# A change to a kernel

A Trainium2 kernel in raw Bass. Each change is traced through the code before it is run; then its result is given, and at the end why.

## The inputs

From the reference program:

~~~python
D_MODEL = 1024
BATCH = 1
SEQ = 1024
DEPTH = 1
HEAD_DIM = 64
SSM_WIDTH = 3 * D_MODEL // 8
FFT_WIDTH = D_MODEL // 4
ATT_WIDTH = D_MODEL - SSM_WIDTH - FFT_WIDTH
SSM_GROUP = 16
SSM_GROUPS = SSM_WIDTH // SSM_GROUP
SSM_STATE = 64
FFT_HEADS = FFT_WIDTH // HEAD_DIM
N_Q_HEADS = ATT_WIDTH // HEAD_DIM
N_KV_HEADS = 2
GQA_GROUP = N_Q_HEADS // N_KV_HEADS
KV_WIDTH = N_KV_HEADS * HEAD_DIM
IN_WIDTH = SSM_WIDTH + FFT_WIDTH + ATT_WIDTH + 2 * KV_WIDTH
WINDOW = 128
BLOCK = 128
KV_SPAN = 3 * BLOCK
D_FF = ((8 * D_MODEL // 3 + 255) // 256) * 256
DT_MIN = 1e-3
DT_MAX = 1e-1
RMS_EPS = 1e-6
NEG_INF = -1e30
N_BRANCHES = 4
BRANCH_WIDTH = D_MODEL // N_BRANCHES
LRU_CONV = 4
LRU_BLOCKS = 8
LRU_BLOCK = BRANCH_WIDTH // LRU_BLOCKS
LRU_C = 8.0
POOL_WINDOWS = (2, 4, 8, 16)
POOL_GROUP = BRANCH_WIDTH // len(POOL_WINDOWS)
HGRN_HEADS = 4
HGRN_DK = BRANCH_WIDTH // HGRN_HEADS
HGRN_DV = BRANCH_WIDTH // HGRN_HEADS
HGRN_CHUNK = 64
SCONV_WIDTH = 3
D_FF_2 = 4 * D_MODEL
def setup_inputs(seed=0):
    out = dict(first_inputs(seed))
    for name, value in second_inputs(seed + 1).items():
        if name != "x":
            out[name + "_2"] = value
    return out
def setup_inputs(seed=0):
    import zlib
    import numpy as np
    out = dict(_drawn_inputs(seed))
    spreads = {}
    factors = {'lam_re': 200.0,
     'conv_b': 8.0,
     'lru_b_a_2': 64.0,
     'lru_b_x_2': 30.236,
     'hgrn_norm_2': 14.111,
     'lam_im': 64.0,
     'log_dt': 45.984,
     'b_re': 45.0,
     'b_im': 46.184,
     'c_re': 44.528,
     'c_im': 43.184,
     'lru_conv_b_2': 4.29,
     'pool_scale_2': 3.91}
    for name, (base, spread) in spreads.items():
        noise = np.random.default_rng([zlib.crc32(name.encode()), seed]).standard_normal(out[name].shape)
        drawn = base * np.exp(spread * noise) if base else spread * noise
        out[name] = jnp.asarray(drawn.astype(out[name].dtype))
    for name, factor in factors.items():
        out[name] = (out[name] * factor).astype(out[name].dtype)
    return out
~~~

## The kernel

This version passes the check below. Parts that the changes do not touch are left out, as marked.

~~~python
import math
from contextlib import ExitStack
import numpy as np
import concourse.bass as bass
from concourse import mybir
F32 = mybir.dt.float32
F32R = mybir.dt.float32r
U8 = mybir.dt.uint8
ALU = mybir.AluOpType
ACT = mybir.ActivationFunctionType
AX = mybir.AxisListType
P = 128
T = 1024
D = 1024
NK = 8
EPS = 1e-6
# ... lines 17 to 22 stand in the diff
PI_LO = 3.1415925
HALF = [slice(0, 512), slice(512, T)]
class Marks:
# ... lines 26 to 30 left out
        self.of = {}
        self.fences = {}
        self.engine = None
# ... lines 34 to 39 left out
        self.engine = engine
# ... lines 41 to 52 left out
    def mark(self, name, *key):
        return self.up(1, name, key)
    def dmark(self, name, *key):
        return self.up(16, name, key)
    def done(self, name, *key):
        if self.known:
            return self.sem(name), self.value[(name, *key)]
        return self.sem(name), 0
    def step(self, name):
        assert self.of.setdefault(name, self.engine) == self.engine, name
        self.count[name] = self.count.get(name, 0) + 1
        return self.sem(name), 1
# ... lines 65 to 72 left out
        self.engine = engine
        self.met = {}
    def wait_ge(self, sem, value):
        if self.met.get(sem.name, 0) < value:
            self.met[sem.name] = value
            self.engine.wait_ge(sem, value)
class Dry:
    def matmul(self, *a, **k):
        return self
    transpose = activation = tensor_tensor = tensor_scalar = scalar_tensor_tensor = tensor_copy = matmul
    tensor_reduce = tensor_tensor_scan = reciprocal = memset = copy_predicated = dma_start = wait_ge = then_inc = matmul
PARAM_COLS = {}
def _cols(names):
    at = 0
# ... lines 87 to 137 left out
        self.t, self.kind, self.i, self.n, self.half, self.bank, self.free = t, kind, i, n, half, bank, free
        self.chunk = self.pos = self.j = 0
EVAC_ON_DVE = ("f1d", "f2d")
class Plan:
    def __init__(self):
        self.seq = []
        self.tiles = []
# ... lines 145 to 151 left out
    def put(self, *step):
        self.seq.append(step)
        self.had.add(step)
    def load(self):
# ... lines 156 to 237 left out
def plan_kernel():
    p = Plan()
    def ada(j, n0):
# ... lines 241 to 247 left out
    def tables():
        p.put("tab_load")
        yield
        for k in range(6):
            p.put("tab", k)
            yield
        for b0 in range(0, NG, GB):
            p.put("tab_v", b0)
            yield
            p.put("tab_w", b0)
            yield
            p.put("tab_vst", b0)
            p.put("tab_k", b0)
            yield
            p.put("tab_wst", b0)
# ... lines 263 to 275 stand in the diff
            yield from g
    def first_norm():
        p.put("x_load")
        g0 = chained(ada(0, 0), ada(1, 8))
# ... lines 280 to 284 left out
        for _ in range(3):
            p.load()
# ... lines 287 to 295 left out
    tab = tables()
# ... lines 297 to 388 left out
        for pr in range(2):
# ... lines 390 to 619 left out
def build(nc, t):
    ctx = ExitStack()
    with ctx:
        def sb(name, shape, dt=F32, c=ctx, side=None):
            return c.enter_context(nc.sbuf_tensor(name, list(shape), dt, side=side))
        PSB = [ctx.enter_context(nc.psum_tensor(f"ps{i}", [P, 512], F32)) for i in range(4)]
        PSS = ctx.enter_context(nc.psum_tensor("pss", [P, 2, 512], F32))
        PSC = [ctx.enter_context(nc.psum_tensor(f"pc{i}", [P, 512], F32)) for i in range(2)]
        par = sb("par", [P, NPAR])
        ident = sb("ident", [P, P])
# ... lines 630 to 632 left out
        r8 = sb("r8", [P, NG])
        halfpi = sb("halfpi", [P, 1])
        A = sb("act", [P, 2, NK, T], F32R)
        wraw = sb("wraw", [P, 3, 1024])
        whl = sb("whl", [P, 3, 2, 1024], F32R)
        rcol = sb("rcol", [P, 4])
        cp = ExitStack()
        new = lambda name, *shape: sb(name, list(shape), c=cp, side="right")
# ... lines 641 to 652 stand in the diff
        X0 = sb("x0", [P, NK, T], c=c0)
        tmp0 = [sb(f"tmp{b}", [P, 512], c=c0) for b in range(4)]
        c0.close()
# ... lines 656 to 674 left out
        new = lambda name, *shape: sb(name, list(shape), c=c2, side="right")
# ... lines 676 to 741 left out
        msk = sb("msk", [P, 8, 128], U8, c=c6)
# ... lines 743 to 756 left out
        def col(name, i=0, n=1):
            at = PARAM_COLS[name][0] + i
# ... lines 759 to 762 left out
        SHIFT = {0: gm(0), 1: gm(3), 2: None, 4: None}
        SRC = {0: X0, 1: Y[1], 2: Y[2], 4: Y[4]}
        TMP = {0: [b[:, :] for b in tmp0], **tmp}
# ... lines 766 to 770 left out
        tiles = plan.tiles
        chunk_of = {"f1d": ffn_chunks(22), "f2d": ffn_chunks(32)}
        last_up = {"f1": 21, "f2": 31}
        S = Marks(lambda name: ctx.enter_context(nc.semaphore(name)))
        done, mark, dmark, step, last = S.done, S.mark, S.dmark, S.step, S.last
# ... lines 776 to 817 left out
        def tensor(pe):
# ... lines 819 to 827 left out
            def mm(i):
# ... lines 829 to 834 left out
                if down:
                    c0, k = chunk_of[g.kind][g.chunk]
                    src, cols, ks = H[g.kind[:2]], [(g.pos * k + e) * 128 for e in range(k)], [c0 + e for e in range(k)]
                else:
                    src, cols, ks = A, [128 * k for k in range(8)], list(range(8))
# ... lines 840 to 865 left out
            def ada(j, k, n, free):
# ... lines 867 to 871 left out
                for i in range(8):
                    if j < 2:
                        m = pe.matmul(PSS[:, j, i:i + 1], ring[:, i * 128:i * 128 + 128], col("c", k),
                                      start=k == 0 and i == 0, stop=k == 7, skip_group_check=True)
                    else:
# ... lines 877 to 901 stand in the diff
                w.wait_ge(*done("d_lw", b))
                w.wait_ge(*done("d_ul", 7))
# ... lines 904 to 906 left out
                else:
                    w.wait_ge(*done("tabA", "wt", NG - GB, 0))
                    w.wait_ge(*done("tabA", "ko", NG - GB))
                for i in range(2):
                    for g in range(NB):
                        for d in range(2):
                            m = pe.matmul(PSC[i][64 * d:64 * d + 64, g * 128:g * 128 + 128],
# ... lines 914 to 947 left out
            def att_score(u):
# ... lines 949 to 953 left out
                for g in range(2):
                    pr = slice(64 * g, 64 * g + 64)
# ... lines 956 to 1079 left out
            def hg_sc(tl, lv, h):
# ... lines 1081 to 1086 left out
                pr = slice(64 * h, 64 * h + 64)
# ... lines 1088 to 1147 left out
            steps = {"start": start, "mm": mm, "x_sq": x_sq, "x_rstd": x_rstd, "ada": ada, "tab_k": tab_k,
# ... lines 1149 to 1155 left out
        def vector(v):
            S.begin("DVE")
            w = Waits(v)
            def tt(out, a, b, op):
                return v.tensor_tensor(out, a, b, op)
            def ts(out, a, s1, op0, s2=None, op1=None):
                return v.tensor_scalar(out, a, s1, s2, op0, op1) if op1 is not None else v.tensor_scalar(out, a, s1, None, op0)
# ... lines 1163 to 1170 left out
            def ada(j, k, n, free):
# ... lines 1172 to 1178 left out
            def ada_out(j):
                mj, gj = mod[:, 8 * j:8 * j + 8], gmod[:, j, :]
                if j < 2:
                    w.wait_ge(*done("ada", j, 7))
# ... lines 1183 to 1185 left out
                if j in (1, 4):
                    ts(gj, mj, 1.0, ALU.add).then_inc(*step("adaD"))
# ... lines 1188 to 1201 left out
            def apply(s, half):
                rb, src, c, tm, shift = rb_bank(s, half), SRC[s], HALF[half], TMP[s], SHIFT[s]
# ... lines 1204 to 1212 left out
                for j in range(9):
                    if j < 8:
# ... lines 1215 to 1222 left out
                        stt(tm[j % nt], src[:, j, c], PRE[s](j), rb, ALU.mult, ALU.mult).then_inc(*mark("apD", "t", s, half, j))
                    if j:
                        i = j - 1
                        if shift is not None:
                            w.wait_ge(*done("apA", s, half, i))
                            stt(A[:, 1, i, c], tm[i % nt], shift(i), A[:, 0, i, c].bitcast(F32), ALU.add,
                                ALU.subtract).then_inc(*mark("apD", s, half, i))
                        elif i % 2 == 0:
                            w.wait_ge(*done("apA", s, half, i))
                            tt(A[:, 1, i, c], tm[i % nt], A[:, 0, i, c].bitcast(F32), ALU.subtract).then_inc(
# ... lines 1233 to 1239 stand in the diff
            def tab(k):
                if k == 0:
                    w.wait_ge(*done("tabA", "dt"))
                    tt(ar, re, dt, ALU.mult).then_inc(*mark("tabD", "ar"))
                    chain(tt(ai, im, dt, ALU.mult))
                    chain(ts(n_, ai, 1.0 / TWO_PI, ALU.mult, MAGIC, ALU.add))
                    chain(ts(n_, n_, MAGIC, ALU.subtract))
# ... lines 1247 to 1250 left out
                elif k == 1:
                    ts(q1, r_, PI_LO, ALU.min, -PI_LO, ALU.max).then_inc(*mark("tabD", "q1"))
                    w.wait_ge(*done("tabA", "q2"))
# ... lines 1254 to 1265 stand in the diff
                    chain(tt(sn, sn, mag, ALU.mult))
                    chain(tt(q1, re, re, ALU.mult))
                    chain(tt(q2, im, im, ALU.mult))
# ... lines 1269 to 1276 left out
                    chain(tt(q1, q1, q2, ALU.subtract))
                    chain(tt(q1, q1, den, ALU.mult))
                elif k == 3:
                    bc = lambda a: a.unsqueeze(2).broadcast_to([P, NG, 16])
                    bb = [Bt[:, i, :, :] for i in range(2)]
                    s16 = [R[:, 1488 + 384 * i:1872 + 384 * i].rearrange("p (g c) -> p g c", c=16) for i in range(3)]
                    chain(tt(s16[0], bb[0], bc(n_), ALU.mult))
                    chain(tt(s16[1], bb[1], bc(q1), ALU.mult))
                    chain(tt(s16[0], s16[0], s16[1], ALU.subtract))
                    chain(tt(s16[1], bb[0], bc(q1), ALU.mult))
                    chain(tt(s16[2], bb[1], bc(n_), ALU.mult))
# ... lines 1288 to 1316 stand in the diff
                tt(t0, sr, pi, ALU.mult).then_inc(*step("tabD"))
                chain(tt(t1, si, pr, ALU.mult))
                if neg:
                    m = stt(d_im, t0, -1.0, t1, ALU.mult, ALU.subtract)
                else:
                    m = tt(d_im, t0, t1, ALU.add)
                m.then_inc(*mark("tabD", name, b0))
                w.wait_ge(*last("tabD"))
# ... lines 1325 to 1339 stand in the diff
                at = 1536 * b
                ph, co, si = (R[:, at + 512 * i:at + 512 * i + 512].rearrange("p (g k) -> p g k", k=128) for i in range(3))
                if n == 0:
                    for e in range(2):
                        w.wait_ge(*done(f"d_vs{e}", NG - 2 * GB + e * GB))
                    w.wait_ge(*done("d_ws", NG - GB))
                    w.wait_ge(*done("d_ks", NG - 1))
                    w.wait_ge(*done("tab", "ko", NG - GB))
                    w.wait_ge(*done("tabA", "ko", NG - GB))
                if n >= 4:
                    w.wait_ge(*done(f"d_cs{b}", n - 4))
                chain(tt(ph, q1[:, gs].unsqueeze(2).broadcast_to([P, 4, 128]),
# ... lines 1352 to 1361 stand in the diff
                w.wait_ge(*done("tabA", "r8"))
                tables_made()
                if b:
                    w.wait_ge(*done("ssmD", "h2", b - 1))
# ... lines 1366 to 1372 stand in the diff
                x = [PSC[i][:, :].rearrange("p (g k) -> p g k", k=128) for i in range(2)]
                cs_, sn_ = Cb[:, 0, :, :], Cb[:, 1, :, :]
# ... lines 1375 to 1381 left out
                tt(h1, h1, t1, ALU.subtract).then_inc(*mark("ssmD", "h1", b))
            def ssm_scan(b):
                for i in (1, 0):
                    src, dst = (q[:, i, :, :].rearrange("p g k -> p (g k)") for q in (Hb, Mt))
                    w.wait_ge(*(done("ssmD", "h1", b) if i else done("ssmP", "rot", b)))
                    v.tensor_tensor_scan(dst, Rb[:, :, :].rearrange("p g k -> p (g k)"), src, 0.0, ALU.mult,
# ... lines 1388 to 1652 left out
            def hg_st(tl, n):
# ... lines 1654 to 1658 left out
                for h in range(2):
                    pr = c_ = slice(64 * h, 64 * h + 64)
# ... lines 1661 to 1699 left out
            def pool(tl, k):
# ... lines 1701 to 1723 left out
                else:
# ... lines 1725 to 1727 left out
                    tt(s4, s4, x, ALU.subtract).then_inc(*mark("poolD", "d", tl))
                    for half in range(2):
                        w.wait_ge(*done("pool", tl, half))
                        ts(s2[:, HALF[half]], PSC[half][:, :], col("pscale", tl), ALU.mult).then_inc(
# ... lines 1732 to 1746 left out
            def merge(n, half):
# ... lines 1748 to 1756 left out
                if k == 0:
                    tt(M[:, j, c], sgn[:, c], PSC[half][:, :], ALU.mult).then_inc(*mark("mgD", "p", n, half))
                else:
                    tt(sgn[:, c], sgn[:, c], PSC[half][:, :], ALU.mult).then_inc(*mark("mgD", "p", n, half))
                    w.wait_ge(*last("mgD"))
                    tt(M[:, j, c], M[:, j, c], sgn[:, c], ALU.add).then_inc(*mark("mgD", "m", n, half))
            def m_split(half, j):
                if j % 4 != 3:
                    w.wait_ge(*done("msA", half, j))
                    tt(A[:, 1, j, HALF[half]], M[:, j, HALF[half]], A[:, 0, j, HALF[half]].bitcast(F32),
                       ALU.subtract).then_inc(*mark("msD", half, j))
            def fence(k, pe_too):
# ... lines 1769 to 1775 stand in the diff
                     "f1_init": f1_init, "h1_gate": h1_gate, "h1_val": h1_val, "h2": h2, "b2_init": b2_init,
                     "hg_init": hg_init, "hg_f": hg_f, "hg_lv": hg_lv, "hg_sc": hg_sc, "hg_e": hg_e, "hg_st": hg_st,
                     "hg_out": hg_out, "lru": lru, "pool": pool, "sconv": sconv, "merge": merge, "m_split": m_split,
                     "fence": fence}
            for kind, *args in plan.seq:
                if kind in steps:
                    steps[kind](*args)
        def scalar(a):
            S.begin("ACT")
            w = Waits(a)
            def av(out, in_, func, bias=None, scale=1.0, accum=None):
                kw = {"scale": scale}
                if bias is not None:
                    kw["bias"] = bias
                if accum is not None:
                    kw["accum_out"] = accum
                return a.activation(out, in_, func, **kw)
            def start():
                a.dma_start(par[:, :], t["par"]).then_inc(*dmark("d_par"))
                a.dma_start(ident[:, :], t["ident"]).then_inc(*dmark("d_ident"))
# ... lines 1796 to 1817 left out
            def apply(s, half):
                c, tm, shift = HALF[half], TMP[s], SHIFT[s]
# ... lines 1820 to 1884 left out
            def chain(m):
                m.then_inc(*step("tabA"))
                w.wait_ge(*last("tabA"))
            def sincos(co, si, ph, key):
                av(co, ph, ACT.Abs).then_inc(*step("tabA"))
                chain(av(si, ph, ACT.Sin, scale=TURN))
                w.wait_ge(*done("ones", "halfpi"))
                av(co, co, ACT.Sin, bias=halfpi[:, 0:1], scale=-TURN).then_inc(*mark("tabA", *key))
            def tab(k):
                dt, ar, ai, n_, r_, mag, cs, sn, den, q1, q2, psi = (tw[:, i, :] for i in range(12))
                if k == 0:
                    w.wait_ge(*done("d_tab", "dI"))
                    av(dt, sp4[:, 2, :], ACT.Exp).then_inc(*mark("tabA", "dt"))
                elif k == 1:
                    w.wait_ge(*done("tabD", "ar"))
                    av(mag, ar, ACT.Exp).then_inc(*step("tabA"))
                    w.wait_ge(*done("tabD", "q1"))
                    av(sn, q1, ACT.Sin).then_inc(*step("tabA"))
                    av(q2, q1, ACT.Abs).then_inc(*mark("tabA", "q2"))
# ... lines 1904 to 1914 stand in the diff
                Wt = R[:, 4416:5184]
                if b0:
                    w.wait_ge(*done("d_ws", b0 - GB))
                for i in range(2):
                    w.wait_ge(*done("tab", "wt", b0, i))
                    av(Wt[:, i * 384:i * 384 + 384], PSC[i][:, 0:384], ACT.Copy).then_inc(*mark("tabA", "wt", b0, i))
            def tab_ko(b0):
                w.wait_ge(*done("tab", "ko", b0))
# ... lines 1923 to 1929 stand in the diff
                ph, co, si = (R[:, at + 512 * i:at + 512 * i + 512].rearrange("p (g k) -> p g k", k=128) for i in range(3))
                w.wait_ge(*done("tabD", "ph", n))
                sincos(co, si, ph, ("cs", n))
            def ssm_out(b):
                gs = slice(b * NB, b * NB + NB)
                w.wait_ge(*done("ssm", "y", b))
                av(U[:, gs, :], PSC[0][:, :].rearrange("p (g k) -> p g k", k=128), ACT.Copy).then_inc(*mark("ssmA", "y", b))
                w.wait_ge(*last("ssmA"))
                for s in range(1, 8, 2):
                    a.dma_start(y_rows(b, s), U[16 * s:16 * s + 16, gs, :]).then_inc(*dmark("d_ysa", b, s))
# ... lines 1940 to 1943 left out
            def glu(j, half):
# ... lines 1945 to 1950 left out
                av(sg[:, half, :], PSC[half][:, :], ACT.Sigmoid).then_inc(*mark("gluA", "sig", j, half))
            def glu_out(j, half):
# ... lines 1953 to 1955 left out
                av(oh, sg[:, half, :].rearrange("p (t k) -> p t k", k=128), ACT.Copy).then_inc(*mark("gluA", "hi", j, half))
            def att_v():
                for b in range(2):
                    w.wait_ge(*done("att", "v", b))
                    av(vrow[:, 4 * b:4 * b + 4, :], PSB[2 + b][:, :].rearrange("p (n d) -> p n d", d=128),
                       ACT.Copy).then_inc(*mark("attA", "v", b))
            def att_exp(u):
# ... lines 1963 to 1966 left out
                for g in range(2):
                    av(sc[:, g, 0:wd], sc[:, g, 0:wd], ACT.Exp, bias=sm[:, 2 + g:3 + g], accum=sm[:, 6 + g:7 + g]).then_inc(
                        *step("attA"))
                av(sm[:, 8:10], sm[:, 4:6], ACT.Exp).then_inc(*mark("attA", "exp", u))
            def att_t(u, free):
                lo, hi = span(UNITS[u][1])
                for g in range(2):
# ... lines 1974 to 1977 left out
                    av(pts[g][:, 0:hi - lo], PSB[tb][:, 0:hi - lo], ACT.Copy).then_inc(*mark("attA", "pt", u, g))
            def att_out(u):
                i, n = UNITS[u]
                if n % 4 == 3:
# ... lines 1982 to 1984 left out
                    av(A[:, 0, 5 + i, c], PSB[3][:, :], ACT.Copy).then_inc(*mark("attA", "o", i, n // 4))
# ... lines 1986 to 2120 left out
            def gate_ld(n):
                if n < 2:
                    for q in (plan.n_fill - 2, plan.n_fill - 1):
                        w.wait_ge(*done(f"d_gs{q % 2}", q))
                    a.dma_start(sgm[n % 3][:, :], t["gs"][n]).then_inc(*dmark(f"d_gl{n % 3}a", n))
            def m_split(half, j):
# ... lines 2127 to 2129 left out
                av(A[:, 0, j, c], M[:, j, c], ACT.Copy).then_inc(*mark("msA", half, j))
# ... lines 2131 to 2133 left out
            steps = {"start": start, "x_load": x_load, "x_again": x_again, "x_sq": x_sq, "x_rstd": x_rstd, "apply": apply,
# ... lines 2135 to 2144 left out
        def gpsimd(g_):
            S.begin("POOL")
            w = Waits(g_)
            def tt(out, a, b, op):
                return g_.tensor_tensor(out, a, b, op)
            def split(n):
# ... lines 2151 to 2153 left out
                tt(whl[:, s, 1, :], wraw[:, s, :], whl[:, s, 0, :].bitcast(F32), ALU.subtract).then_inc(*mark("lo", n))
            def apply(s, half):
                if SHIFT[s] is None:
                    c, tm = HALF[half], TMP[s]
                    for j in range(1, 8, 2):
                        w.wait_ge(*done("apA", s, half, j))
                        tt(A[:, 1, j, c], tm[j % len(tm)], A[:, 0, j, c].bitcast(F32), ALU.subtract).then_inc(
                            *mark("apP", s, half, j))
            def ada(j, k, n, free):
# ... lines 2163 to 2165 left out
                if n >= 20:
                    w.wait_ge(*done("ada", *ADA_AT[n - 4]))
                elif b < 3:
                    w.wait_ge(*done(f"d_us{b}"))
                else:
                    w.wait_ge(*done("attA", "v", 1))
# ... lines 2172 to 2178 stand in the diff
            def tab_wst(b0):
                w.wait_ge(*done("tabA", "wt", b0, 1))
                g_.dma_start(t["wscr"][:, :, b0:b0 + GB, :], R[:, 4416:5184].rearrange("p (i g n) -> p i g n", i=2, n=128)
                             ).then_inc(*dmark("d_ws", b0))
            def tab_kst(b0):
                w.wait_ge(*done("tabA", "ko", b0))
                for g in range(GB):
                    g_.dma_start(t["kscr"][b0 + g], R[32 * g:32 * g + 16, 5184:5424]).then_inc(*dmark("d_ks", b0 + g))
            def tab_cst(n):
                at = 1536 * (n % 4)
                w.wait_ge(*done("tabA", "cs", n))
                g_.dma_start(t["cscr"][:, :, 4 * n:4 * n + 4, :],
                             R[:, at + 512:at + 1536].rearrange("p (i g k) -> p i g k", i=2, k=128)
# ... lines 2192 to 2202 left out
            def glu_out(j, half):
                oh, ol = (A[:, e, j, :].rearrange("p (k t) -> p t k", t=8)[:, 4 * half:4 * half + 4, :] for e in range(2))
                w.wait_ge(*done("gluA", "hi", j, half))
                tt(ol, sg[:, half, :].rearrange("p (t k) -> p t k", k=128), oh.bitcast(F32), ALU.subtract).then_inc(
# ... lines 2207 to 2213 left out
            def h1_val(i):
                w.wait_ge(*done("hidA", "f1", i))
                tt(H["f1"][:, 1, i % Hn, :], pad[2 * i % 3][:, 1:T + 1], H["f1"][:, 0, i % Hn, :].bitcast(F32),
                   ALU.subtract).then_inc(*mark("hidP", "f1", i))
            def h2(i):
                w.wait_ge(*done("hidA", "f2", i))
                tt(H["f2"][:, 1, i % Hn, :], rl[i % 3][:, :], H["f2"][:, 0, i % Hn, :].bitcast(F32),
                   ALU.subtract).then_inc(*mark("hidP", "f2", i))
            def m_split(half, j):
                if j % 4 == 3:
                    c = HALF[half]
                    w.wait_ge(*done("msA", half, j))
                    tt(A[:, 1, j, c], M[:, j, c], A[:, 0, j, c].bitcast(F32), ALU.subtract).then_inc(*mark("msP", half, j))
# ... lines 2227 to 2229 left out
            steps = {"split": split, "apply": apply, "ada": ada, "tab_vst": tab_vst, "tab_wst": tab_wst, "tab_kst": tab_kst,
# ... lines 2231 to 2235 left out
        def sync(q):
# ... lines 2237 to 2239 left out
            def enter():
                for f in pending:
                    w.wait_ge(*f)
                del pending[:]
            def fence(k, pe_too):
                pending.extend(S.at_fence(k))
            def load(n):
# ... lines 2247 to 2251 left out
            def ada(j, k, n, free):
                if j >= 2:
                    return
                if n >= 4:
                    w.wait_ge(*done("ada", *ADA_AT[n - 4]))
# ... lines 2257 to 2276 stand in the diff
                q.dma_start(alt[:, :], t["alt"]).then_inc(*dmark("d_alt"))
            def u_store(i, t_):
                enter()
                w.wait_ge(*evac_done(t_))
                q.dma_start(t["uscr"][i], uT[:, i, :, :].rearrange("p t k -> p (t k)")).then_inc(*dmark(f"d_us{i}"))
            def load_w(b):
                if b < 6:
                    if b:
                        w.wait_ge(*done("ssm", "x", b - 1))
                    else:
                        w.wait_ge(*done("d_ws", NG - GB))
# ... lines 2288 to 2293 left out
            def load_tv(b):
                if b < 6:
                    if b:
                        w.wait_ge(*done("ssm", "y", b - 1))
                    for s in range(8):
                        src = bass.AP(tensor=t["kscr"].tensor, offset=b * NB * 3840 + (7 - s) * 16,
                                      ap=[[240, 16], [3840, NB], [1, 128]])
                        q.dma_start(Tb[16 * s:16 * s + 16, :, :], src).then_inc(*dmark("d_lt", b, s))
# ... lines 2302 to 2308 stand in the diff
                    w.wait_ge(*done(f"d_vs{e}", NG - 2 * GB + e * GB))
                for n in range(2, 6):
# ... lines 2311 to 2314 left out
                for s in range(8):
                    src = bass.AP(tensor=t["uscr"].tensor, offset=128 * s, ap=[[1024, 16], [16 * 1024, NG], [1, 128]])
                    q.dma_start(U[16 * s:16 * s + 16, :, :], src).then_inc(*dmark("d_ul", s))
# ... lines 2318 to 2320 left out
            def ssm_x(b):
# ... lines 2322 to 2333 left out
            def glu_load():
                w.wait_ge(*done("d_ysa", 5, 7))
                w.wait_ge(*done("d_ysb", 5, 6))
                w.wait_ge(*done("ada", 5, 7))
# ... lines 2338 to 2344 left out
            def fft_load():
                w.wait_ge(*done("att", "o", 23, 1))
                w.wait_ge(*done("attD", "o", 2, 1))
                w.wait_ge(*done("ada", 5, 7))
# ... lines 2349 to 2402 left out
            def gate_st(n, t_):
                w.wait_ge(*evac_done(t_))
                q.dma_start(t["gs"][n], sgt[n % 2][:, :]).then_inc(*dmark(f"d_gs{n % 2}", n))
            def gate_ld(n):
                enter()
                if n >= 2:
# ... lines 2409 to 2412 left out
                    q.dma_start(sgm[n % 3][:, :], t["gs"][n]).then_inc(*dmark(f"d_gl{n % 3}s", n))
            def end():
# ... lines 2415 to 2421 stand in the diff
                     "b2_load": b2_load, "b2_init": b2_init, "hg_init": hg_init, "yb_load": yb_load, "lru": lru,
                     "pool": pool, "sconv": sconv, "gate_st": gate_st, "gate_ld": gate_ld, "fence": fence, "end": end}
            for kind, *args in plan.seq:
                if kind in steps:
                    steps[kind](*args)
# ... lines 2427 to 2454 left out
        per = 8 // k
# ... lines 2456 to 2460 left out
def _constants():
# ... lines 2462 to 2467 left out
    for tp in range(8):
        r = slice(tp * 128, tp * 128 + 128)
# ... lines 2470 to 2472 left out
    m = np.arange(64)
    a64 = (m[:, None] * m[None, :]) % 64 * (2 * np.pi / 64)
    c64 = np.zeros((128, 2, 128))
    for b in range(2):
        q = slice(64 * b, 64 * b + 64)
        c64[q, 0, q] = np.cos(a64) / 256
        c64[q, 1, q] = np.sin(a64) / 256
    out["c64"] = c64.astype(f)
# ... lines 2481 to 2499 stand in the diff
    nz[:, 0] = 0
    out["nz"] = nz
    hm = np.zeros((128, 8, 128), f)
    sidx, tidx = np.arange(128)[:, None], np.arange(128)[None, :]
# ... lines 2504 to 2508 left out
    pos = np.arange(1, 1025, dtype=f)
# ... lines 2510 to 2515 left out
    per = 128 // n
# ... lines 2517 to 2521 left out
def _layout(v):
# ... lines 2523 to 2542 left out
    one = np.ones((64, 64), np.float32)
    bd = np.concatenate([_blocks(v["lru_w_a_2"][0], 32), _blocks(v["lru_w_x_2"][0], 32), _blocks(v["pool_w_2"][0], 64),
                         _blocks(np.stack([one, one]), 64), np.zeros((1, 128, 128), np.float32)])
    a["bd"] = np.ascontiguousarray(bd.transpose(1, 0, 2))
    G, S = 24, 64
    p = np.empty((2, S, 3, G), np.float32)
# ... lines 2549 to 2551 left out
    a["ssm_p"] = p.reshape(128, 3, G)
    b = np.stack([v["b_re"][0], v["b_im"][0]]).transpose(1, 3, 0, 2, 4)
# ... lines 2554 to 2560 stand in the diff
    par = np.empty((128, NPAR), np.float32)
    def put(name, x):
        at, n = PARAM_COLS[name]
        par[:, at:at + n] = x
# ... lines 2565 to 2571 left out
    put("sink", np.array([s[3 * g + i] for i in range(3) for g in range(2)], np.float32)[None, :])
    put("eps", np.float32(EPS))
# ... lines 2574 to 2598 left out
~~~

## The check

Each version is built for the chip and then run in the instruction-level simulator with its race detector on. The run must end, and the outputs must be finite and agree with the reference within bounds. A version can fail by a data race, a semaphore race, a deadlock, NaN or inf, wrong values, a read of memory that it has not written, or a refusal by the build. The simulator fills memory that was never written with NaN and refuses most reads of bytes that still belong to an earlier tile.

## Change 1, to the kernel above

~~~diff
--- before.py
+++ after.py
@@ -17,6 +17,8 @@
 NG = 24
 GB = 3
 NB = 4
+VAT = (768, 1536)
+WAT = (2304, 3072)
 TWO_PI = 2.0 * math.pi
 TURN = 6.283185
 MAGIC = 12582912.0
@@ -263,13 +265,10 @@
             p.put("tab_ko", b0)
             yield
             p.put("tab_kst", b0)
-        p.put("tab_kl")
         for n in range(6):
             p.put("tab_cs", n)
             yield
             p.put("tab_cst", n)
-        p.put("tab_end")
-        yield
         p.had.add("tables")
     def chained(*gens):
         for g in gens:
@@ -641,12 +640,12 @@
         sp4 = new("ssmp", P, 3, NG)
         Bt = new("Bt", P, 2, NG, 16)
         Ct = new("Ct", P, 2, NG, 16)
-        ex = new("exps", P, 31)
-        msk15 = new("mask15", P, 15)
+        ex = new("exps", P, 16)
         kidx = new("kidx", P, 128)
         tw = new("tabw", P, 12, NG)
-        PW = new("pow", P, 2, NG, 31)
-        dI = new("dI", 16, NG, 16)
+        PW = new("pow", P, 2, NG, 16)
+        Cn = new("Cn", P, NG, 16)
+        dI = new("dI", P, NG, 16)
         R = new("tab", P, 6192)
         c0 = ExitStack()
         ring0 = [sb(f"adaw{b}", [P, 1024], c=c0) for b in range(4)]
@@ -877,25 +876,33 @@
                         m = pe.matmul(PSB[1][:, i:i + 1], ring[:, i * 128:i * 128 + 128], col("c", k), start=True, stop=True)
                 m.then_inc(*mark("ada", j, k))
             def tab_k(b0):
+                at = WAT[b0 // GB % 2]
                 w.wait_ge(*done("d_ident"))
                 w.wait_ge(*done("tabD", "w", b0))
                 if b0:
                     w.wait_ge(*done("tabA", "ko", b0 - GB))
                 for i in range(2):
-                    if b0:
-                        w.wait_ge(*done("tabA", "wt", b0 - GB, i))
                     for g in range(GB):
                         m = pe.transpose(PSC[i][:, g * 128:g * 128 + 128],
-                                         R[:, 2208 + i * 384 + g * 128:2336 + i * 384 + g * 128], ident[:, :])
+                                         R[:, at + i * 384 + g * 128:at + 128 + i * 384 + g * 128], ident[:, :])
                     m.then_inc(*mark("tab", "wt", b0, i))
             def tab_ko(b0):
-                w.wait_ge(*done("tabD", "k", b0))
+                at = VAT[b0 // GB % 2]
+                w.wait_ge(*done("tabD", "v", b0))
+                w.wait_ge(*done("tabD", "cn"))
                 w.wait_ge(*done("tabA", "wt", b0, 1))
+                fw, bw = slice(0, 64), slice(64, 128)
                 for g in range(GB):
-                    o = PSC[1][32 * g:32 * g + 16, 0:240]
+                    o0, o1 = (PSC[e][32 * g:32 * g + 16, :] for e in range(2))
                     for i in range(2):
-                        at = 2976 + 720 * i + 240 * g
-                        m = pe.matmul(o, Bt[:, i, b0 + g, :], R[:, at:at + 240], start=i == 0, stop=i == 1)
+                        b, q = Bt[:, i, b0 + g, :], at + 384 * i + 128 * g
+                        pe.matmul(o0[:, 0:112], b[bw, :], R[bw, q + 16:q + 128], start=i == 0, stop=i == 1)
+                        pe.matmul(o1[:, 128:240], b[fw, :], R[fw, q:q + 112], start=i == 0, stop=i == 1)
+                for g in range(GB):
+                    o1 = PSC[1][32 * g:32 * g + 16, 112:128]
+                    pe.matmul(o1, Bt[:, 0, b0 + g, :], Ct[:, 0, b0 + g, :], start=True, stop=False)
+                    pe.matmul(o1, Bt[:, 1, b0 + g, :], Cn[:, b0 + g, :], start=False, stop=False)
+                    m = pe.matmul(o1, ident[:, 0:16], dI[:, b0 + g, :], start=False, stop=True)
                 m.then_inc(*mark("tab", "ko", b0))
             def ssm_x(b):
                 b0 = b * NB
@@ -1233,7 +1240,7 @@
                                 *mark("apD", s, half, i))
             re, im, ld = sp4[:, 0, :], sp4[:, 1, :], sp4[:, 2, :]
             dt, ar, ai, n_, r_, mag, cs, sn, den, q1, q2, psi = (tw[:, i, :] for i in range(12))
-            s31 = [R[:, i * 744:i * 744 + 744].rearrange("p (g e) -> p g e", e=31) for i in range(2)]
+            s_pw = [R[:, i * 384:i * 384 + 384].rearrange("p (g e) -> p g e", e=16) for i in range(2)]
             def chain(m):
                 m.then_inc(*step("tabD"))
                 w.wait_ge(*last("tabD"))
@@ -1254,12 +1261,12 @@
                     ts(q2, q2, math.pi / 2, ALU.subtract).then_inc(*mark("tabD", "q2"))
                     chain(ts(psi, r_, 1.0 / TWO_PI, ALU.mult))
                 elif k == 2:
-                    bg = lambda a: a.unsqueeze(2).broadcast_to([P, NG, 31])
-                    be = ex[:, :].unsqueeze(1).broadcast_to([P, NG, 31])
-                    tt(s31[0], bg(ar), be, ALU.mult).then_inc(*mark("tabD", "s31"))
-                    chain(tt(s31[1], bg(psi), be, ALU.mult))
-                    chain(ts(PW[:, 0, :, :], s31[1], MAGIC, ALU.add, MAGIC, ALU.subtract))
-                    tt(s31[1], s31[1], PW[:, 0, :, :], ALU.subtract).then_inc(*mark("tabD", "ph31"))
+                    bg = lambda a: a.unsqueeze(2).broadcast_to([P, NG, 16])
+                    be = ex[:, :].unsqueeze(1).broadcast_to([P, NG, 16])
+                    tt(s_pw[0], bg(ar), be, ALU.mult).then_inc(*mark("tabD", "s_pw"))
+                    chain(tt(s_pw[1], bg(psi), be, ALU.mult))
+                    chain(ts(PW[:, 0, :, :], s_pw[1], MAGIC, ALU.add, MAGIC, ALU.subtract))
+                    tt(s_pw[1], s_pw[1], PW[:, 0, :, :], ALU.subtract).then_inc(*mark("tabD", "ph_pw"))
                     w.wait_ge(*done("tabA", "cs"))
                     chain(tt(cs, cs, mag, ALU.mult))
                     chain(ts(cs, cs, -1.0, ALU.add))
@@ -1288,29 +1295,23 @@
                     chain(tt(bb[1], s16[1], s16[2], ALU.add))
                     chain(v.tensor_copy(bb[0], s16[0]))
                 elif k == 4:
-                    w.wait_ge(*done("tabA", "cos31"))
-                    chain(tt(PW[:, 0, :, :], PW[:, 0, :, :], s31[0], ALU.mult))
-                    chain(tt(PW[:, 1, :, :], PW[:, 1, :, :], s31[0], ALU.mult))
-                    bm = msk15[:, :].unsqueeze(1).broadcast_to([P, NG, 15])
-                    chain(tt(PW[:, 0, :, 0:15], PW[:, 0, :, 0:15], bm, ALU.mult))
-                    chain(tt(PW[:, 1, :, 0:15], PW[:, 1, :, 0:15], bm, ALU.mult))
+                    w.wait_ge(*done("tabA", "cos_pw"))
+                    chain(tt(PW[:, 0, :, :], PW[:, 0, :, :], s_pw[0], ALU.mult))
+                    chain(tt(PW[:, 1, :, :], PW[:, 1, :, :], s_pw[0], ALU.mult))
+                    ts(Cn[:, :, :], Ct[:, 1, :, :], -1.0, ALU.mult).then_inc(*mark("tabD", "cn"))
                     chain(ts(q1, psi, 8.0, ALU.mult))
                     chain(ts(q2, q1, MAGIC, ALU.add))
                     chain(ts(q2, q2, MAGIC, ALU.subtract))
                     chain(tt(q1, q1, q2, ALU.subtract))
-            bigs = {"v": (1440, 8), "w": (2208, 8), "k": (2976, 15)}
-            tm = [R[:, 720 * i:720 * i + 720] for i in range(2)]
+            tm = [R[:, 384 * i:384 * i + 384] for i in range(2)]
             def cmul(src, name, off, b0, neg):
                 gs = slice(b0, b0 + GB)
-                at, nblk = bigs[name]
-                if name == "v" and (b0 // GB) % 2:
-                    at = 5424
-                n = GB * nblk * 16
-                v4 = lambda a: a[:, 0:n].rearrange("p (g e c) -> p g e c", e=nblk, c=16)
+                at = (VAT if name == "v" else WAT)[b0 // GB % 2]
+                v4 = lambda a: a.rearrange("p (g e c) -> p g e c", e=8, c=16)
                 t0, t1 = v4(tm[0]), v4(tm[1])
-                d_re, d_im = v4(R[:, at:at + n]), v4(R[:, at + n:at + 2 * n])
-                pr, pi = (PW[:, i, gs, off:off + nblk].unsqueeze(3).broadcast_to([P, GB, nblk, 16]) for i in range(2))
-                sr, si = (src[:, i, gs, :].unsqueeze(2).broadcast_to([P, GB, nblk, 16]) for i in range(2))
+                d_re, d_im = v4(R[:, at:at + 384]), v4(R[:, at + 384:at + 768])
+                pr, pi = (PW[:, i, gs, off:off + 8].unsqueeze(3).broadcast_to([P, GB, 8, 16]) for i in range(2))
+                sr, si = (src[:, i, gs, :].unsqueeze(2).broadcast_to([P, GB, 8, 16]) for i in range(2))
                 tt(t0, sr, pr, ALU.mult).then_inc(*step("tabD"))
                 chain(tt(t1, si, pi, ALU.mult))
                 chain(tt(d_re, t0, t1, ALU.subtract))
@@ -1325,15 +1326,12 @@
             def tab_v(b0):
                 if b0 >= 2 * GB:
                     w.wait_ge(*done(f"d_vs{b0 // GB % 2}", b0 - 2 * GB))
-                cmul(Ct, "v", 15, b0, True)
+                    w.wait_ge(*done("tab", "ko", b0 - 2 * GB))
+                cmul(Ct, "v", 0, b0, True)
             def tab_w(b0):
-                if b0:
-                    w.wait_ge(*done("tab", "wt", b0 - GB, 1))
-                cmul(Bt, "w", 23, b0, False)
-            def tab_k(b0):
-                if b0:
-                    w.wait_ge(*done("tab", "ko", b0 - GB))
-                cmul(Ct, "k", 0, b0, True)
+                if b0 >= 2 * GB:
+                    w.wait_ge(*done("tab", "wt", b0 - 2 * GB, 1))
+                cmul(Bt, "w", 8, b0, False)
             def tab_cs(n):
                 b = n % 4
                 gs = slice(4 * n, 4 * n + 4)
@@ -1352,10 +1350,6 @@
                          kidx[:, :].unsqueeze(1).broadcast_to([P, 4, 128]), ALU.mult))
                 chain(ts(co, ph, MAGIC, ALU.add, MAGIC, ALU.subtract))
                 tt(ph, ph, co, ALU.subtract).then_inc(*mark("tabD", "ph", n))
-            def tab_end():
-                kb = PW[0:16, 0, :, :].rearrange("p g e -> p (g e)")[:, 0:NG * 16].rearrange("p (g n) -> p g n", n=16)
-                w.wait_ge(*done("d_kl"))
-                tt(kb, kb, dI[:, :, :], ALU.add).then_inc(*mark("tabD", "kb"))
             def ssm_x(b):
                 gs = slice(b * NB, b * NB + NB)
                 w.wait_ge(*done("d_nz"))
@@ -1366,7 +1360,7 @@
                 tt(Rb[:, :, :], nz[:, :].unsqueeze(1).broadcast_to([P, NB, 128]),
                    r8[:, gs].unsqueeze(2).broadcast_to([P, NB, 128]), ALU.mult).then_inc(*mark("ssmD", "rb", b))
             def tables_made():
-                w.wait_ge(*done("d_kl2"))
+                w.wait_ge(*done("d_ks", NG - 1))
                 for e in range(4):
                     w.wait_ge(*done(f"d_cs{e}", 4 + e if e < 2 else e))
             def ssm_rot(b):
@@ -1769,7 +1763,7 @@
                 for f in S.at_fence(k):
                     w.wait_ge(*f)
             steps = {"start": start, "ada": ada, "ada_out": ada_out, "x_rstd": x_rstd, "apply": apply, "tab": tab,
-                     "tab_v": tab_v, "tab_w": tab_w, "tab_k": tab_k, "tab_cs": tab_cs, "tab_end": tab_end, "ssm_x": ssm_x,
+                     "tab_v": tab_v, "tab_w": tab_w, "tab_cs": tab_cs, "ssm_x": ssm_x,
                      "ssm_rot": ssm_rot, "ssm_scan": ssm_scan, "ssm_back": ssm_back, "glu_out": glu_out,
                      "att_score": att_score, "att_norm": att_norm, "att_out": att_out, "fft_w": fft_w, "fft_c": fft_c,
                      "fft_out": fft_out, "nadd": nadd, "r_rstd": r_rstd, "r_add": r_add, "r_rstd2": r_rstd2, "ev": ev,
@@ -1904,11 +1898,11 @@
                     w.wait_ge(*done("tabD", "q2"))
                     av(cs, q2, ACT.Sin, scale=-1.0).then_inc(*mark("tabA", "cs"))
                 elif k == 2:
-                    w.wait_ge(*done("tabD", "s31"))
-                    s31 = [R[:, i * 744:i * 744 + 744].rearrange("p (g e) -> p g e", e=31) for i in range(2)]
-                    av(s31[0], s31[0], ACT.Exp).then_inc(*step("tabA"))
-                    w.wait_ge(*done("tabD", "ph31"))
-                    sincos(PW[:, 0, :, :], PW[:, 1, :, :], s31[1], ("cos31",))
+                    w.wait_ge(*done("tabD", "s_pw"))
+                    s_pw = [R[:, i * 384:i * 384 + 384].rearrange("p (g e) -> p g e", e=16) for i in range(2)]
+                    av(s_pw[0], s_pw[0], ACT.Exp).then_inc(*step("tabA"))
+                    w.wait_ge(*done("tabD", "ph_pw"))
+                    sincos(PW[:, 0, :, :], PW[:, 1, :, :], s_pw[1], ("cos_pw",))
                 elif k == 4:
                     av(r8[:, :], ar, ACT.Exp, scale=8.0).then_inc(*mark("tabA", "r8"))
             def tab_k(b0):
@@ -1923,7 +1917,9 @@
                 if b0:
                     w.wait_ge(*done("d_ks", b0 - 1))
                 for g in range(GB):
-                    av(R[32 * g:32 * g + 16, 5184:5424], PSC[1][32 * g:32 * g + 16, 0:240], ACT.Copy).then_inc(
+                    pr = slice(32 * g, 32 * g + 16)
+                    av(R[pr, 5184:5296], PSC[0][pr, 0:112], ACT.Copy).then_inc(*step("tabA"))
+                    av(R[pr, 5296:5424], PSC[1][pr, 112:240], ACT.Copy).then_inc(
                         *(mark("tabA", "ko", b0) if g == GB - 1 else step("tabA")))
             def tab_cs(n):
                 at = 1536 * (n % 4)
@@ -2172,7 +2168,7 @@
                 g_.dma_start(ring1[b], t["w_ada"][j, k]).then_inc(*dmark(f"d_ap{b}", n))
             def tab_vst(b0):
                 vb = b0 // GB % 2
-                at = 5424 if vb else 1440
+                at = VAT[vb]
                 w.wait_ge(*done("tabD", "v", b0))
                 g_.dma_start(t["vscr"][:, :, b0:b0 + GB, :], R[:, at:at + 768].rearrange("p (i g n) -> p i g n", i=2, n=128)
                              ).then_inc(*dmark(f"d_vs{vb}", b0))
@@ -2257,20 +2253,9 @@
                 q.dma_start(ring0[n % 4][:, :], t["w_ada"][j, k]).then_inc(*dmark(f"d_as{n % 4}", n))
             def tab_load():
                 for name, dst, src in (("sp4", sp4, "ssm_p"), ("Bt", Bt, "ssm_b"), ("Ct", Ct, "ssm_c"), ("ex", ex, "exps"),
-                                       ("msk15", msk15, "mask15"), ("kidx", kidx, "kidx"), ("dI", dI, "dI")):
+                                       ("kidx", kidx, "kidx"), ("dI", dI, "dI")):
                     full = tuple(slice(None) for _ in dst.shape)
                     q.dma_start(dst[full], t[src]).then_inc(*dmark("d_tab", name))
-            kb = PW[0:16, 0, :, :].rearrange("p g e -> p (g e)")[:, 0:NG * 16].rearrange("p (g n) -> p g n", n=16)
-            kdiag = t["kscr"][:, :, 112:128].rearrange("g c n -> c g n")
-            def tab_kl():
-                enter()
-                w.wait_ge(*done("d_ks", NG - 1))
-                w.wait_ge(*done("tabD", "k", NG - GB))
-                q.dma_start(kb, kdiag).then_inc(*dmark("d_kl"))
-            def tab_end():
-                enter()
-                w.wait_ge(*done("tabD", "kb"))
-                q.dma_start(kdiag, kb).then_inc(*dmark("d_kl2"))
             def mix_load():
                 enter()
                 q.dma_start(dist[:, :], t["dist"]).then_inc(*dmark("d_dist"))
@@ -2302,7 +2287,7 @@
                     q.dma_start(Vb, t["vscr"][:, :, b * NB:b * NB + NB, :]).then_inc(*dmark("d_lv", b))
             def ssm_load():
                 enter()
-                w.wait_ge(*done("d_kl2"))
+                w.wait_ge(*done("d_ks", NG - 1))
                 w.wait_ge(*done("tab", "ko", NG - GB))
                 w.wait_ge(*done("tabA", "ko", NG - GB))
                 for e in range(2):
@@ -2415,7 +2400,7 @@
                 for name, n in S.count.items():
                     if S.of[name] in ("SP", "ACT", "POOL") and name.startswith("d_"):
                         w.wait_ge(S.sem(name), n)
-            steps = {"load": load, "ada": ada, "tab_load": tab_load, "tab_kl": tab_kl, "tab_end": tab_end,
+            steps = {"load": load, "ada": ada, "tab_load": tab_load,
                      "mix_load": mix_load, "u_store": u_store, "ssm_load": ssm_load, "ssm_x": ssm_x, "ssm_back": ssm_back,
                      "ssm_y": ssm_y, "ssm_out": ssm_out, "glu_w": glu_w, "glu_load": glu_load, "fft_load": fft_load,
                      "fft_s": fft_s, "x_again": x_again, "x_store": x_store, "r_store": r_store, "wb_load": wb_load,
@@ -2481,19 +2466,13 @@
     dist = np.abs(np.arange(128)[:, None] + 128 - np.arange(384)[None, :]).astype(f)
     out["dist"] = np.where(dist <= 128, -dist, f(-1e30)).astype(f)
     out["alt"] = (1 - 2 * (np.arange(128) % 2)).astype(f)[:, None]
-    ex = np.zeros((128, 31), f)
-    msk = np.zeros((128, 15), f)
-    j = np.arange(15)
-    ex[:64, 0:15] = np.maximum(j - 7, 0)
-    ex[64:, 0:15] = np.maximum(7 - j, 0)
-    msk[:64] = j >= 7
-    msk[64:] = j <= 7
+    ex = np.zeros((128, 16), f)
     e = np.arange(8)
-    ex[:64, 15:23] = e + 1
-    ex[64:, 15:23] = 8 - e
-    ex[:64, 23:31] = 7 - e
-    ex[64:, 23:31] = e
-    out["exps"], out["mask15"] = ex, msk
+    ex[:64, 0:8] = e + 1
+    ex[64:, 0:8] = 8 - e
+    ex[:64, 8:16] = 7 - e
+    ex[64:, 8:16] = e
+    out["exps"] = ex
     k = np.arange(128, dtype=f)
     out["kidx"] = np.tile(k, (128, 1))
     nz = np.ones((128, 128), f)
@@ -2554,7 +2533,7 @@
     a["ssm_b"] = np.ascontiguousarray(b).reshape(128, 2, G, 16)
     c = np.stack([v["c_re"][0], v["c_im"][0]]).transpose(3, 0, 1, 2)
     a["ssm_c"] = np.ascontiguousarray(np.concatenate([c, c]))
-    dI = np.zeros((16, G, 16), np.float32)
+    dI = np.zeros((128, G, 16), np.float32)
     i16 = np.arange(16)
     dI[i16, :, i16] = v["d_skip"][0].reshape(G, 16).T
     a["dI"] = dI
~~~

### Trace

1. Hunks in order.
 - Constants: `VAT = (768, 1536)`, `WAT = (2304, 3072)`, column starts in R.
 - Plan: `tab_kl`, `tab_end` and one `yield` go.
 - Buffers: `ex` 31 to 16 columns, `msk15` gone, `PW` 31 to 16, new `Cn`, `dI` from 16 to 128 partitions.
 - PE `tab_k` reads R at `WAT` and drops its `wt` wait. PE `tab_ko` forms the k table from v, in PSC[0] and PSC[1].
 - DVE: `s31` becomes `s_pw` (R 0:768); `tab` 2 and 4, `cmul`, `tab_v` and `tab_w` change; `tab_k` and `tab_end` go; `tables_made` waits on `d_ks`.
 - ACT: `s_pw`; `tab_ko` evacuates two banks.
 - POOL: `tab_vst` at `VAT`.
 - SP: `tab_load` shorter, the k diagonal round trip gone, `ssm_load` waits on `d_ks`.
 - Host: `exps` of 16 columns, `dI` zero padded.

2. R map. `tm` holds 0:384 and 384:768; v slots are 768:1536 and 1536:2304; w slots are 2304:3072 and 3072:3840; `Wt` is 4416:5184; the k output is 5184:5424. Nothing overlaps, and 6192 bounds it. `s16` in `tab(3)` spans 1488:2640, crossing v and w slots, but those are DVE writes closed by `chain` before `tab_v(0)`. `s_pw` ends at 768, so `tab(3)` does not disturb it between `tab(2)` and `tab(4)`.

3. Space in the right-side group. `PW` falls from 2·24·31·4 = 5952 to 3072 bytes, `Cn` adds 1536, `ex` and `msk15` lose 60 each, and `dI` keeps 1536 per partition. The net is 1464 bytes less.

4. `tab(2)`. DVE writes `s_pw[0]` with `mark("tabD", "s_pw")`, and ACT waits on it before `Exp` in place. DVE marks `ph_pw`, and ACT's `sincos` waits for that before writing `PW`. The final activation marks `cos_pw`, and DVE `tab(4)` waits on it before it multiplies. All names match on both sides. Exponents: `ex[:, 0:8]` is e+1 forward and 8-e backward; `ex[:, 8:16]` is 7-e and e. `cmul` uses offset 0 for v and 8 for w, the contents formerly at 15 and 23.

5. Is `Cn` written before PE reads it? `ts(Cn[:, :, :], Ct[:, 1, :, :], -1.0, ALU.mult).then_inc(*mark("tabD", "cn"))` runs in `tab(4)`; PE waits on `done("tabD", "cn")`. `Ct` is loaded before: ACT waits for `d_tab` at "dI", the last of six loads, value 96, which needs every increment of all six, and DVE starts after `tabA` "dt". That also covers `dI` and `ex`. `ident` is covered by the `d_ident` wait in `tab_k`.

6. Does the new product equal the old table? Old block j had forward exponent j-7 for j ≥ 7 and backward 7-j for j ≤ 7, the rest masked. Blocks 8 to 14 need forward exponents 1 to 7, which are v blocks 0 to 6: `R[fw, q:q + 112]` into columns 128:240. Blocks 0 to 6 need backward 7 down to 1, which are v blocks 1 to 7: `R[bw, q + 16:q + 128]` into 0:112. Block 7 has exponent 0 on both halves: real part Ct re and, with `neg`, imaginary part -Ct im, which is `Cn`, over K = 128. Then `ident[:, 0:16]` transposed times `dI` gives dI rows 0 to 15, the sum that `tab_end` used to add at columns 112:128. Values agree.

7. Accumulation flags. For g = 0 the quadrant of PSC[0] opens and closes one group; PSC[1] columns 128:240 open and close another; only then does the later loop use `start=True` at 112:128. The Trainium skill's PSUM page says such a start clears bits over the whole bank and quadrant but leaves the data, and the earlier group is already complete. g = 1 and g = 2 use quadrants 32 and 64. No open group is cut.

8. Row tiles. The PSUM page warns that different row tiles may not write one bank and quadrant at the same time. Rows 64:128 write only PSC[0]; rows 0:64 write only PSC[1]. Two matmuls with disjoint rows therefore never share a bank here. The following full K = 128 matmul shares rows 0:64 with the forward tile, so it cannot run beside it as a disjoint row tile; it also begins in quadrant 0, while the last forward pair wrote quadrant 2. Starts at 0 and 64 with 64 rows and output starts 0, 32 and 64 are legal positions. Operands are fp32 in SBUF with outputs of at most 112 columns in one bank.

9. Does PE overwrite PSC[0] before ACT drains the transposes? `tab_ko` waits on `tabA` "wt" b0, 1, which follows i = 0 on the same ACT counter. The next `tab_k(b0)` waits on `tabA` "ko" b0-GB; that count lies after both `wt` marks of b0-GB and after both copies of every g, since only the last g's second copy carries the mark. The removed `wt` wait is implied.

10. ACT evacuation. It waits on `tab` "ko", raised by the last matmul; the TensorE page says matmuls complete in program order, so PSC[0] is covered too. Columns 0:112 go to R 5184:5296 and 112:240 to 5296:5424; all 240 were written. Before overwriting, `d_ks` b0-1 is waited; at b0 = 3 that is 48, all three stores.

11. v slot reuse. b0 = 0 and 3 use fresh slots. At b0 = 6, `tab_v` waits `d_vs0` for 0 and `tab` "ko" 0, covering the store and the new PE reader. At b0 = 21 it waits on 15 for both, through `d_vs1`. `tab_vst` reads `VAT[vb]` with the same parity.

12. w slot reuse. At b0 = 6, `tab_w` waits `tab` "wt" 0, 1, the last transpose of that slot; at 21 it waits on 15. `tm` is private to DVE, and `cmul` ends with `w.wait_ge(*last("tabD"))`.

13. Could the longer DVE lead deadlock? Each new wait names a step placed earlier in the plan: `tab_ko(0)` precedes `tab_v(6)`, and engines walk `plan.seq` in order. No cycle follows.

14. Waits lost with `d_kl2`. It implied that all k stores landed and the diagonal was rewritten. Now the diagonal is in the store itself, so `d_ks` NG-1, value 384, suffices for DRAM reads in `ssm_load`. For reused SBUF, `ssm_load` still waits `tab` "ko" NG-GB; PE reached it after `tabD` "w" 21, so `PW`, `Bt`, `Ct`, `Cn` and `dI` have no remaining reader among the printed steps. DVE gets the same from `tab_cs(0)`, which waits `tab` "ko" and `tabA` "ko" before R is reused from 0; its `d_vs` waits name 18 and 21, the last of each parity.

15. `tab_cs(1)` writes 1536:3072 and `tab_cs(2)` writes 3072:4608, over v, w and `Wt`. PE's last `ko` comes after its last `wt`, and `d_ws` NG-GB covers `Wt`. Closed.

16. Names and shapes. No printed line still uses `msk15`, `s31`, `kb`, `d_kl` or `tabD` "k". The DRAM declarations for `exps` and `dI` are left out; nothing printed fixes the old shapes. The consumer of the generator's yields is left out too; one fewer yield alters only interleaving.

17. Weighing. No fault was found. The riskiest new access is PE's direct read of the v slot that DVE rewrites two rounds later; `w.wait_ge(*done("tab", "ko", b0 - 2 * GB))` closes it. Second is the pair of row tiles, closed by giving each its own bank. What remains is the unprinted declaration of input shapes and a builder's view of the mixed row tiles. The forecast is that the version passes.

Verdict before the run: it passes the check (chance of passing: 85 in 100).

### Result

The version passed the check.

## Why change 1 passed

A near version failed with a data race:

~~~text
PsumBankConflict: PSUM bank conflict (core 0): PE WRITE(pc1) and the earlier PE WRITE(pc1) both use PSUM bank 7, partitions 0-31, and nothing orders them: the earlier instruction is PE instruction #90 and engine PE is only synchronized with PE instructions through #78. PSUM collision: two Tensor Engine matmuls from different row tiles (stationary operands at SBUF partitions 64 and 0, tiling mode 64x32) write the same PSUM bank quadrant (partitions 0-15 and 0-15) without ordering. The PE array runs different row tiles of one tiling mode concurrently; on trn2 this is NRT error 1004 (PSUM_COLLISION) at 4 or more fp32 columns per matmul and silently wrong sums at 1-2 columns.
[cut]
~~~

From that version to this one (the hunks that bear on the fault; one other is left out):

~~~diff
--- before.py
+++ after.py
@@ -896,14 +894,14 @@
                 fw, bw = slice(0, 64), slice(64, 128)
                 for g in range(GB):
-                    o = PSC[1][32 * g:32 * g + 16, 0:240]
-                    c = (Ct[:, 0, b0 + g, :], Cn[:, b0 + g, :])
-                    for part in range(3):
-                        for i in range(2):
-                            b, q = Bt[:, i, b0 + g, :], at + 384 * i + 128 * g
-                            oc, l, r = ((o[:, 0:112], b[bw, :], R[bw, q + 16:q + 128]), (o[:, 112:128], b, c[i]),
-                                        (o[:, 128:240], b[fw, :], R[fw, q:q + 112]))[part]
-                            m = pe.matmul(oc, l, r, start=i == 0, stop=i == 1 and part != 1)
-                        if part == 1:
-                            pe.matmul(oc, ident[:, 0:16], dI[:, b0 + g, :], start=False, stop=True)
+                    o0, o1 = (PSC[e][32 * g:32 * g + 16, :] for e in range(2))
+                    for i in range(2):
+                        b, q = Bt[:, i, b0 + g, :], at + 384 * i + 128 * g
+                        pe.matmul(o0[:, 0:112], b[bw, :], R[bw, q + 16:q + 128], start=i == 0, stop=i == 1)
+                        pe.matmul(o1[:, 128:240], b[fw, :], R[fw, q:q + 112], start=i == 0, stop=i == 1)
+                for g in range(GB):
+                    o1 = PSC[1][32 * g:32 * g + 16, 112:128]
+                    pe.matmul(o1, Bt[:, 0, b0 + g, :], Ct[:, 0, b0 + g, :], start=True, stop=False)
+                    pe.matmul(o1, Bt[:, 1, b0 + g, :], Cn[:, b0 + g, :], start=False, stop=False)
+                    m = pe.matmul(o1, ident[:, 0:16], dI[:, b0 + g, :], start=False, stop=True)
                 m.then_inc(*mark("tab", "ko", b0))
             def ssm_x(b):
@@ -1920,5 +1918,7 @@
                     w.wait_ge(*done("d_ks", b0 - 1))
                 for g in range(GB):
-                    av(R[32 * g:32 * g + 16, 5184:5424], PSC[1][32 * g:32 * g + 16, 0:240], ACT.Copy).then_inc(
+                    pr = slice(32 * g, 32 * g + 16)
+                    av(R[pr, 5184:5296], PSC[0][pr, 0:112], ACT.Copy).then_inc(*step("tabA"))
+                    av(R[pr, 5296:5424], PSC[1][pr, 112:240], ACT.Copy).then_inc(
                         *(mark("tabA", "ko", b0) if g == GB - 1 else step("tabA")))
             def tab_cs(n):
~~~

The riskiest place is PE `tab_ko`, where the k table now comes from matmuls whose stationary operands are half height: `b[bw, :]` starts at partition 64, `b[fw, :]` at 0. The rule is on the Trainium skill's PSUM page: different row tiles may not write one PSUM bank at the same time, and software must order them. The message states the same.

The passing version gives each row tile its own bank: `o0[:, 0:112]` in PSC[0] takes the rows from 64, `o1[:, 128:240]` in PSC[1] the rows from 0. ACT then collects two banks, `PSC[0][pr, 0:112]` and `PSC[1][pr, 112:240]`.

The near version wrote all three parts into `o = PSC[1][32 * g:32 * g + 16, 0:240]`. Its message names pc1, partitions 0-15 on both sides, stationary partitions 64 and 0, mode 64x32. Likely the pair is the `bw` product into `o[:, 0:112]` and the `fw` product into `o[:, 128:240]` for g = 0. The full-height matmuls of part 1 stood between them in program order, and the checker still counted the two as unordered.

In the passing version the full-height matmuls run in a second loop, into columns 112:128. The chip was not run; the message gives error 1004 there.

The trace in hindsight. The forecast was right, and step 8 decided it: "Two matmuls with disjoint rows therefore never share a bank here." The near run confirms that sharing the bank is the fault.

One side remark in step 8 is true but incomplete: "while the last forward pair wrote quadrant 2". With g = 0, 1, 2 the outputs start at 32 * g, so the last is indeed quadrant 2, but g = 0 also wrote quadrant 0 of that bank. Step 8's other ground is that full-height matmuls overlap the rows of the forward tile; the pass settles for the checker only that these writes are accepted.

Step 16 rested on left-out declarations of `exps` and `dI`; the pass settles that they fit.

To carry over. When a full-height matmul is split into products whose stationary operands start at different partitions, check that no two row tiles of one tiling mode write the same PSUM bank and quadrant without ordering; program order on PE is not enough for them.
